# A change to a kernel

A Trainium2 kernel in raw Bass. Each change is traced through the code before it is run; then its result is given, and at the end why.

## The inputs

From the reference program:

~~~python
D_MODEL = 1024
BATCH = 1
SEQ = 512
DEPTH = 1
CHUNK = 64
SGU_BLOCK = 128
D_A = 1024
A_GROUPS = 8
A_GROUP_DIM = D_A // A_GROUPS
D_B = 1024
POOL_WINDOWS = (2, 4, 8, 16)
B_GROUPS = len(POOL_WINDOWS)
B_GROUP_DIM = D_B // B_GROUPS
D_C = 1024
CONV_WIDTH = 3
N_BRANCH = 3
SPLIT_SIZES = (D_A, D_A, D_A, D_B, D_B, D_C, D_C, D_C, D_C, N_BRANCH * D_MODEL)
N_IN = sum(SPLIT_SIZES)
SPLIT_OFFSETS = tuple(int(o) for o in np.cumsum(SPLIT_SIZES)[:-1])
RMS_EPS = 1e-6
LN_EPS = 1e-5
DEPTH_2 = 2
N_EVEN = (DEPTH_2 + 1) // 2
N_ODD = DEPTH_2 // 2
EPS = 1e-6
W_A = 1024
S5_GROUP = 16
S5_GROUPS = W_A // S5_GROUP
S5_STATE = 64
S5_DT_MIN = 1e-3
S5_DT_MAX = 1e-1
W_B = 1024
CONV_K = 31
EV_INNER = W_A + W_B
EV_IN = 2 * W_A + 3 * W_B
GLA_HEADS = 4
GLA_DV = 2048
GLA_DK = GLA_DV // 2
GLA_HK = GLA_DK // GLA_HEADS
GLA_HV = GLA_DV // GLA_HEADS
GLA_LOWRANK = 16
GLA_TAU = 16.0
GLA_CHUNK = 64
OD_IN = 2 * GLA_DK + 2 * GLA_DV + GLA_LOWRANK
_drawn_inputs = setup_inputs
def setup_inputs(seed=0):
    out = dict(first_inputs(seed))
    for name, value in second_inputs(seed + 1).items():
        if name != "x":
            out[name + "_2"] = value
    return out
def setup_inputs(seed=0):
    import zlib
    import numpy as np
    out = dict(_drawn_inputs(seed))
    spreads = {}
    factors = {'sgu_ln_g': 4.017,
     'sgu_ln_b': 8.0,
     'sgu_b': 3.22,
     'pool_b': 8.0,
     'conv_b': 8.0,
     's5_lambda_re_2': 200.0,
     's5_b_glu_2': 8.0,
     'conv_ln_b_2': 3.204,
     's5_lambda_im_2': 28.376,
     's5_log_dt_2': 30.528,
     's5_b_re_2': 38.88,
     's5_b_im_2': 39.656,
     's5_c_re_2': 39.024,
     's5_c_im_2': 38.84}
    for name, (base, spread) in spreads.items():
        noise = np.random.default_rng([zlib.crc32(name.encode()), seed]).standard_normal(out[name].shape)
        drawn = base * np.exp(spread * noise) if base else spread * noise
        out[name] = __import__('jax').numpy.asarray(drawn.astype(out[name].dtype))
    for name, factor in factors.items():
        out[name] = (out[name] * factor).astype(out[name].dtype)
    return out
~~~

## The kernel

This version passes the check below. Parts that the changes do not touch are left out, as marked.

~~~python
from contextlib import ExitStack
import numpy as np
import concourse.bass as bass
from concourse import mybir
F32 = mybir.dt.float32
F32R = mybir.dt.float32r
U32 = mybir.dt.uint32
ALU = mybir.AluOpType
ACT = mybir.ActivationFunctionType
P = 128
SEQ = 512
D = 1024
KT = D // P
TT = SEQ // P
# ... lines 15 to 31 left out
HEADS = 4
HK = 256
HV = 512
# ... lines 35 to 132 left out
V_AT, R_AT, QK_AT = 0, 4, 8
HST = 5
HSEQ_ACT, HSEQ_DVE = 6, 13
def out_at(last):
    return QK_AT if last else QK_AT + 4
def head_base(h):
    return h * HEAD_CHUNKS + (N_STATIC + 4)
def loaded(h, at, last=False):
    before = 16 * transfers(N_STATIC - RING) + 32
    return h * 80 + before + {V_AT: 16, R_AT: 32, QK_AT: 48 if last else 64, QK_AT + 4: 80}[at]
# ... lines 143 to 145 left out
class Order:
    def __init__(self, eng, sem):
        self.eng, self.sem, self.n, self.base = eng, sem, 0, 0
    def inc(self, instruction):
        instruction.then_inc(self.sem, 1)
        self.n += 1
        return self.n
    def wait(self, n=None):
        self.eng.wait_ge(self.sem, self.base + (self.n if n is None else n))
def three_branch_s5_gla_kernel(nc, a, out):
    ctx = ExitStack()
    with ctx:
# ... lines 158 to 178 left out
        YH = put("YH", "YH", [KT, SEQ], F32R)
        YL = put("YL", "YL", [KT, SEQ], F32R)
        ident = put("ident", "ident", [P])
# ... lines 182 to 185 left out
        CH = put("CH", "R1", [KT, PPAD + SEQ])
        U = put("U", "R2", [KT, SEQ])
        X = put("X", "R3", [TT, D])
        WIN = put("WIN", "R3", [3, PPAD + SEQ])
# ... lines 190 to 219 left out
        STAT = put("STAT", "SMALL", [4, 4], skip=272)
        BNA = put("BNA", "SMALL", [4, 2], skip=336)
        EPS = put("EPS", "SMALL", [2], skip=368)
# ... lines 223 to 235 left out
        XST = put("XST", "SMALL", [10, TT])
# ... lines 237 to 250 left out
        S = put("S", "YH", [2, PAIRS, NCH])
# ... lines 252 to 256 left out
        ET = put("ET", "R1", [2, SEQ], skip=12288)
# ... lines 258 to 261 left out
        KE = put("KE", "R4", [2, SEQ], skip=4096)
# ... lines 263 to 268 left out
        RR = put("RR", "R5", [4, SEQ], skip=8192)
# ... lines 270 to 276 left out
        OH = put("OH", "YH", [4, SEQ], F32R)
        OL = put("OL", "YH", [4, SEQ], F32R, skip=8192)
# ... lines 279 to 288 left out
        ON = put("ON", "YL", [TT, HV], skip=8192)
        KX = put("KX", "YL", [2, SEQ], skip=8192)
        QX = put("QX", "YL", [2, SEQ], F32R, skip=12288)
        PS = ctx.enter_context(nc.psum_tensor("PS", [P, 8, NC], F32))
# ... lines 293 to 299 left out
        w_hi, w_lo, weights_used = sem("w_hi"), sem("w_lo"), sem("weights_used")
# ... lines 301 to 333 left out
        e_abs, g_scan, e_q, e_ke, e_d, dec_in, qd_done, kx_done, qx_done = (sem(n) for n in (
            "e_abs", "g_scan", "e_q", "e_ke", "e_d", "dec_in", "qd_done", "kx_done", "qx_done"))
        lr_out, g_out, kt_out, sc_out, d_out, o_out, ot_out = (sem(n) for n in (
            "lr_out", "g_out", "kt_out", "sc_out", "d_out", "o_out", "ot_out"))
        qk_copied, v_copied, r_copied, kt_copied = (sem(n) for n in (
            "qk_copied", "v_copied", "r_copied", "kt_copied"))
        g_read, ats_copied, on_done, y2_add = (sem(n) for n in (
            "g_read", "ats_copied", "on_done", "y2_add"))
        o_sq, o_std, o_f, o_hi, o_lo, rr_in, st_done = (sem(n) for n in (
            "o_sq", "o_std", "o_f", "o_hi", "o_lo", "rr_in", "st_done"))
        y2_zero = sem("y2_zero")
# ... lines 345 to 349 left out
        halves_done, y2_half, yg_done = sem("halves_done"), sem("y2_half"), sem("yg_done")
        def col(name, kt, n=1):
# ... lines 352 to 371 left out
        A, B = [PS[:, 4 + m, :] for m in range(4)], [PS[:, m, :] for m in range(4)]
        def turned_x2(t):
            return PS[:, 2 * (t % 2):2 * (t % 2) + 2, :].rearrange("p b (k n) -> p (b k) n", n=P)
        def tile_of(x, t):
            return x[:, :, t * P:(t + 1) * P]
# ... lines 377 to 379 left out
        def _(sp):
# ... lines 381 to 394 left out
            def halves_out(dst, src, which):
                for g in range(2):
                    half = slice(64 * g, 64 * g + 64)
                    sp.dma_start(dst[half, :, half], src(half)).then_inc(which, 16)
            def chunk(n, src, first=False):
# ... lines 400 to 402 left out
                elif n >= RING:
                    sp.wait_ge(w_lo, n - RING + 1)
# ... lines 405 to 418 left out
            def section(name, src, col0, rows=D):
                n0 = chunks_before(name + ".0")
# ... lines 421 to 428 left out
                with sp.Fori(0, 2) as u:
                    for q in range(per):
                        slot = q % RING
                        sp.wait_ge(w_lo, u * per + (n0 + q - RING + 1))
# ... lines 433 to 519 left out
            def head_chunk(n, j, pieces):
                if summed(N_STATIC - 1) and n is N_STATIC and j < RING:
                    sp.wait_ge(w_neg, n + (j - RING + 1) - SUM_FROM)
                else:
                    sp.wait_ge(w_lo, n + (j - RING + 1))
# ... lines 525 to 529 left out
            def qk_in(n, h):
                for q in range(4):
                    head_chunk(n, q, [(0, HK, in_rows(q, h * HK, HK)), (HK, HK, in_rows(q, h * HK + HEADS * HK, HK))])
# ... lines 533 to 535 left out
            def values_in(n, h):
                for q in range(4):
                    head_chunk(n, V_AT + q, [(0, HV, in_rows(q, h * HV + 2 * HEADS * HK, HV))])
            values_in(N_STATIC, 0)
            gu_rows(0)
            def head(h, last, first=False):
# ... lines 542 to 546 left out
                for q in range(4):
                    head_chunk(n, R_AT + q, [(0, HV, in_rows(q, h * HV + (2 * HEADS * HK + HEADS * HV), HV))])
                if not last:
                    sp.wait_ge(g_out, h + 1)
                    gu_rows(h + 1)
                    qk_in(n + QK_AT, h + 1)
                for u in range(2):
                    for q in range(2):
                        head_chunk(n, out_at(last) + 2 * u + q,
                                   [(0, NC, od_out[bass.ds(h * HV + q * 2 * P, 2 * P), u * NC:(u + 1) * NC])])
            head(0, False, True)
# ... lines 558 to 564 stand in the diff
                sp.dma_start(tokens(out[0])[:, t, :], YO2[:, t, :]).then_inc(fin_out, 16)
            sp.wait_ge(fin_out, 16 * TT)
        @block.gpsimd
        def _(pool):
            seq = Order(pool, pool_seq)
            seq.inc(pool.memset(ident[:, :], 0.0))
            seq.inc(pool.memset(MJ8[:, :, :], 1.0))
            pool.memset(EPS[:, 0:1], RMS_EPS).then_inc(consts, 1)
            pool.memset(EPS[:, 1:2], LN_EPS).then_inc(consts, 1)
            seq.wait()
            pool.affine_select(out=ident[:, :], in_=ident[:, :], compare_op=ALU.not_equal, fill=1.0, base=0,
                               pattern=[[-1, P]], channel_multiplier=1).then_inc(consts, 1)
            seq.inc(pool.affine_select(out=MJ8[:, :, :], in_=MJ8[:, :, :], compare_op=ALU.is_ge, fill=0.0, base=0,
                                       pattern=[[-64, 2], [-16, 4]], channel_multiplier=1))
            seq.wait()
            seq.inc(pool.affine_select(out=MJ8[:, :, :], in_=MJ8[:, :, :], compare_op=ALU.is_ge, fill=0.0, base=15,
# ... lines 581 to 614 left out
            ts(l[K], l[K], ROUND, -1.0, ALU.subtract, ALU.mult)
# ... lines 616 to 754 left out
            pool.memset(MJ8[:, 0, 2:3], 0.0).then_inc(y2_add, 8)
            pool.wait_ge(xn2, 4)
            pool.memset(YO2[:, :, :], 0.0).then_inc(y2_zero, 1)
        @block.scalar
        def _(act):
# ... lines 760 to 765 left out
            def split(count=4):
                for n in range(state["chunk"], min(state["chunk"] + count, N_STATIC)):
# ... lines 768 to 770 left out
                    act.activation(WH[:, n % RING, :, :], WR[:, n % RING, :, :], ACT.Copy).then_inc(w_hi, 1)
                    if summed(n):
                        act.activation(WL[:, n % RING, :, :], WR[:, n % RING, :, :], ACT.Copy, scale=-1.0).then_inc(w_neg, 1)
                state["chunk"] = min(state["chunk"] + count, N_STATIC)
            def rms_tile(x, t, junk, sq, std):
                act.activation(junk, x, ACT.Square, accum_out=STAT[:, 0, t:t + 1]).then_inc(sq, 1)
                act.wait_ge(sq, t + 1)
                act.activation(STAT[:, 1, t:t + 1], STAT[:, 0, t:t + 1], ACT.Sqrt, scale=1.0 / D, bias=EPS[:, 0:1]).then_inc(std, 1)
            def load_sqrt(i=0):
                act.activation(BNA[:, i, 0:1], EPS[:, 0:1], ACT.Sqrt)
            def turned(job, kt0, vec):
                for m in range(4):
                    act.wait_ge(side_done, side_after(job, m + 1))
                    act.activation(HH[:, kt0 + m, :], bank(job, m), ACT.Copy, scale=col(vec, kt0 + m)).then_inc(h_hi, 1)
            def hsplit(n, j0, count, value):
                for j in range(j0, j0 + count):
                    act.wait_ge(w_loaded[j % RING], value)
                    act.wait_ge(weights_used, n + (j - RING + 1))
                    act.activation(WH[:, j % RING, :, :], WR[:, j % RING, :, :], ACT.Copy).then_inc(w_hi, 1)
# ... lines 790 to 811 left out
            def y_halves(ready, count, src, kts):
                for kt in kts:
                    act.wait_ge(ready, count(kt))
                    act.activation(YH[:, kt, :], src(kt), ACT.Copy).then_inc(y_hi, 1)
# ... lines 816 to 821 left out
            for i, n in enumerate((116, 128, 120)):
                act.activation(PRM[:, 128 * i:128 * i + n], bank("params", i)[:, 0:n], ACT.Copy).then_inc(banks_act, 1)
            act.activation(LS[:, 0:3, :].rearrange("p i r -> p (i r)"), bank("params", 3)[:, 0:96], ACT.Copy).then_inc(banks_act, 1)
            act.activation(DCOL[:, :], bank("params", 3)[:, 96:P], ACT.Copy).then_inc(banks_act, 1)
# ... lines 826 to 847 left out
            for i, (lags, sign) in enumerate(((GRE, 1.0), (GNI, -1.0))):
                for m in range(2):
                    for g in range(2):
                        half = slice(64 * g, 64 * g + 64)
                        src = bank("c_t", 2 * (i ^ g) + m).rearrange("p (r g q) -> p r g q", g=2, q=S5_GROUP)
                        act.activation(lags[half, 16 * m:16 * m + 16, 0, :], src[half, :, g, :], ACT.Copy, scale=sign).then_inc(banks_act, 1)
# ... lines 854 to 858 left out
            act.activation(STAT[:, 2, :], BNA[:, :, 1], ACT.Sqrt, bias=EPS[:, 1:2]).then_inc(v_std, 1)
# ... lines 860 to 862 left out
            for m in range(2):
                act.activation(SGWT[:, 4 * m:4 * m + 4, :], bank("sgu_t", m).rearrange("p (g i) -> p g i", g=4),
                               ACT.Copy).then_inc(banks_act, 1)
# ... lines 866 to 870 left out
            def wts_out(i):
                act.wait_ge(side_done, side_after(f"w_t.{i}"))
                for m in range(2):
                    act.activation(WTS[:, 0, 8 * i + 4 * m:8 * i + 4 * m + 4, :].rearrange("p r n -> p (r n)"),
                                   bank(f"w_t.{i}", m), ACT.Copy).then_inc(banks_act, 1)
# ... lines 876 to 882 left out
            for i in range(2):
# ... lines 884 to 886 left out
                for m in range(4):
                    half, r0 = slice(64 * (m % 2), 64 * (m % 2) + 64), 8 * (m // 2)
                    act.activation(KS[half, r0:r0 + 8, :, :], bank(f"k.{i}", m)[half, :].rearrange("p (r l q) -> p r l q", r=8, l=T4),
                                   ACT.Copy).then_inc(banks_act, 1)
# ... lines 891 to 937 left out
            for u in range(2):
                for kt in range(4 * u, 4 * u + 4):
                    act.wait_ge(m_acc, 8 + kt + 1)
                    act.activation(HH[:, kt, :], M[:, kt, :], ACT.Copy).then_inc(h_hi, 1)
# ... lines 942 to 944 left out
            def square(x, junk, row, t, sums):
                act.activation(junk, x, ACT.Square, accum_out=XST[:, row, t:t + 1]).then_inc(sums, 1)
# ... lines 947 to 953 left out
            act.activation(XST[:, 2, :], XST[:, 0, :], ACT.Copy, scale=1.0 / D, bias=RMS_EPS).then_inc(x_base, 1)
            for t in range(TT):
# ... lines 956 to 961 left out
                act.activation(XST[:, 6, t:t + 1], XST[:, 4, t:t + 1], ACT.Identity, scale=RMS_EPS / D,
                               bias=XST[:, 3, t:t + 1]).then_inc(x_left, 1)
# ... lines 964 to 967 left out
                act.activation(XST[:, 7, t:t + 1], XST[:, 5, t:t + 1], ACT.Sqrt, scale=1.0 / D,
                               bias=XST[:, 6, t:t + 1]).then_inc(std2, 1)
                act.activation(XST[:, 8, t:t + 1], XST[:, 4, t:t + 1], ACT.Sqrt, scale=1.0 / D,
                               bias=XST[:, 2, t:t + 1]).then_inc(std1, 1)
# ... lines 972 to 980 left out
            for u in range(2):
# ... lines 982 to 985 left out
                for j in range(T4):
                    act.activation(AS[:, u, :, j, :], bank(f"a_in.{u}", j).rearrange("p (g q) -> p g q", q=S5_GROUP),
                                   ACT.Copy).then_inc(banks_act, 1)
# ... lines 989 to 992 left out
            for i in range(4):
                act.wait_ge(side_done, side_after(f"s5_z.{i}"))
                for m in range(4):
                    r0 = 8 * i + 4 * (m % 2)
                    act.activation(S[:, m // 2, r0:r0 + 4, 1:NCH],
                                   bank(f"s5_z.{i}", m).rearrange("p (r c) -> p r c", c=NCH)[:, :, 0:NCH - 1],
                                   ACT.Copy).then_inc(banks_act, 1)
# ... lines 1000 to 1022 left out
            for i in range(2):
                for m in range(4):
                    act.wait_ge(side_done, side_after(f"y_t.{i}", m + 1))
                    act.activation(YH[:, 4 * i + m, :], bank(f"y_t.{i}", m), ACT.Copy).then_inc(y_hi, 1)
            def ya_halves(kts):
                for kt in kts:
                    act.wait_ge(tmp_free, 24 + kt + 1)
                    act.activation(chunked(HH[:, kt, :], True), YA[:, kt, :].rearrange("p (t c) -> p t c", t=T4), ACT.Copy).then_inc(h_hi, 1)
# ... lines 1031 to 1041 left out
            for kt in range(KT):
                act.wait_ge(z_cent, kt + 1)
                act.activation(SQ[:, kt, :], CP[:, kt, CPAD:], ACT.Square).then_inc(z_sq, 1)
# ... lines 1045 to 1047 left out
            act.activation(RS[:, :], bank("moments", 1), ACT.Sqrt, bias=EPS[:, 0:1]).then_inc(banks_act, 1)
            act.activation(BNA[:, 3, 0:1], EPS[:, 0:1], ACT.Silu)
            def z_silu(kts):
                for kt in kts:
                    act.wait_ge(z_norm, kt + 1)
                    act.activation(CP[:, kt, CPAD:], CP[:, kt, CPAD:], ACT.Silu, scale=col("ln_g2", kt),
                                   bias=col("ln_b2", kt)).then_inc(z_act, 1)
                    act.wait_ge(z_act, kt + 1)
                    act.activation(YH[:, kt, :], CP[:, kt, CPAD:], ACT.Copy).then_inc(y_hi, 1)
# ... lines 1057 to 1063 left out
            for u in range(2):
                if u:
                    split()
                for m in range(4):
                    kt = 4 * u + m
                    act.wait_ge(banks_dve, dve_after(f"pw.{u}", m + 1))
                    act.activation(HH[:, kt, :], BZ[:, kt, :], ACT.Copy).then_inc(h_hi, 1)
# ... lines 1071 to 1080 left out
            def x2_hi(t):
                act.wait_ge(x_turned, t + 1)
                act.activation(tile_of(HH, t), turned_x2(t), ACT.Copy).then_inc(h_hi, 1)
            def values_out(t):
# ... lines 1085 to 1088 left out
                act.activation(V2[:, t, :], A[t], ACT.Copy).then_inc(v_copied, 1)
# ... lines 1090 to 1106 left out
            act.activation(LWH[:, :, 0:LOWRANK], LWR[:, :, :], ACT.Copy).then_inc(lw_hi, 1)
            values_out(2)
            def qk_out(n, banks):
                act.wait_ge(weights_used, n)
                for m in range(4):
                    act.activation(QK[:, m, :], banks[m], ACT.Copy).then_inc(qk_copied, 1)
            junk = [ET[:, 0, :], ET[:, 1, :], KX[:, 0, :], KX[:, 1, :]]
            def head(h, last, first=False):
                n = head_base(h)
                seq.base, seq.n = h * HSEQ_ACT, 0
                if first:
                    hsplit(n, V_AT, 2, loaded(h, V_AT))
                    values_out(TT - 1)
                    hsplit(n, V_AT + 2, 2, loaded(h, V_AT))
                    act.wait_ge(gla_consts, 1)
                    act.wait_ge(lr_out, 1)
                    act.activation(LR[0:LOWRANK, :], B[0][0:LOWRANK, :], ACT.Copy).then_inc(lr_copied, 1)
                else:
                    hsplit(n, V_AT, 4, loaded(h, V_AT))
# ... lines 1126 to 1128 left out
                for m in range(2):
                    seq.wait(m + 1)
                    seq.inc(act.activation(ET[:, m, :], ET[:, m, :], ACT.Exp, scale=-1.0))
                for m in range(2):
                    seq.wait(m + 3)
                    act.activation(ET[:, m, :], ET[:, m, :], ACT.Ln, bias=1.0).then_inc(e_abs, 1)
                act.wait_ge(g_scan, h * 2 + 1)
                act.activation(ET[:, :, :], BC[:, :, :], ACT.Exp, scale=1.0 / GLA_TAU).then_inc(e_q, 1)
                act.activation(DEC[:, :, :], BC[:, :, :].rearrange("p k (c t) -> p k c t", t=CHUNK)[:, :, :, CHUNK - 1],
                               ACT.Exp, scale=1.0 / GLA_TAU).then_inc(dec_in, 1)
                if first:
                    hsplit(n, R_AT, 3, loaded(h, R_AT))
                    qk_out(n + 4, A)
                else:
                    hsplit(n, R_AT, 1, loaded(h, R_AT))
                act.wait_ge(qd_done, h + 1)
                act.activation(ET[:, :, :], BC[:, :, :], ACT.Exp, scale=-1.0 / GLA_TAU).then_inc(e_ke, 1)
                if not first:
                    hsplit(n, R_AT + 1, 2, loaded(h, R_AT))
                act.wait_ge(g_scan, h * 2 + 2)
                act.wait_ge(ke_done, h + 1)
                act.activation(ET[:, :, :], KX[:, :, :], ACT.Exp, scale=1.0 / GLA_TAU).then_inc(e_d, 1)
                hsplit(n, R_AT + 3, 1, loaded(h, R_AT))
                if not first:
                    act.wait_ge(weights_used, n + 4)
                    for m in range(4):
                        act.activation(V2[:, m, :], A[m], ACT.Copy).then_inc(v_copied, 1)
                seq.inc(act.activation(STAT[:, 2, 0:1], EPS[:, 0:1], ACT.Silu))
                hsplit(n, QK_AT, 3, loaded(h, QK_AT, last))
                act.wait_ge(weights_used, n + 8)
                for m in range(2):
                    act.activation(RR[:, m, :], B[m], ACT.Silu).then_inc(r_copied, 1)
                act.wait_ge(kt_out, h + 1)
                for m in range(2):
                    act.activation(KTK[:, 2 * m:2 * m + 2, :, :].rearrange("p t k n -> p (t k n)"),
                                   A[m], ACT.Copy).then_inc(kt_copied, 1)
                for m in range(2, 4):
                    act.activation(RR[:, m, :], B[m], ACT.Silu).then_inc(r_copied, 1)
                seq.wait(5)
                seq.inc(act.activation(STAT[:, 2, 0:1], EPS[:, 0:1], ACT.Sqrt))
                act.wait_ge(ats_copied, h * 5 + 5)
                act.activation(ATSH[:, :, :], ATS[:, :, :], ACT.Copy).then_inc(ats_hi, 1)
                def state_hi(t):
                    act.wait_ge(st_done, h * HST + (2 * t + 1))
                    if t == 2:
                        act.wait_ge(st_lo, h * 3 + 2)
                    act.activation(state_halves(t)[0], ST[:, t % 2, :, :], ACT.Copy).then_inc(st_hi, 1)
# ... lines 1176 to 1199 stand in the diff
            head(0, False, True)
            with act.Fori(1, HEADS - 1) as h:
                head(h, False)
            head(HEADS - 1, True)
            for t in range(TT):
                for u in range(2):
                    act.wait_ge(y2_half, 2 * t + u + 1)
                    act.activation(JUNK2[:, u, :], YO2[:, t, u * NC:(u + 1) * NC], ACT.Square,
                                   accum_out=STAT[:, 2 * u, t:t + 1]).then_inc(sq5, 1)
                    if u == 0:
                        act.wait_ge(sq5, 3 * t + 1)
                        act.activation(STAT[:, 1, t:t + 1], STAT[:, 0, t:t + 1], ACT.Copy, scale=1.0 / D, bias=RMS_EPS).then_inc(sq5, 1)
                act.wait_ge(sq5, 3 * t + 3)
                act.activation(STAT[:, 0, t:t + 1], STAT[:, 2, t:t + 1], ACT.Sqrt, scale=1.0 / D,
                               bias=STAT[:, 1, t:t + 1]).then_inc(std5, 1)
        @block.vector
        def _(dve):
            seq = Order(dve, dve_seq)
            state = {"chunk": 0, "via": 0}
            def split(count=4):
                for n in range(state["chunk"], min(state["chunk"] + count, N_STATIC)):
# ... lines 1221 to 1224 left out
                    dve.tensor_tensor(WL[:, s, :, :], WR[:, s, :, :], WH[:, s, :, :].bitcast(F32),
                                      ALU.subtract).then_inc(w_lo, SUM_TO - SUM_FROM + 1 if n == SUM_TO else 1)
# ... lines 1227 to 1230 left out
            def tile_done(job, t, n0):
                if t < TT - 1:
                    dve.wait_ge(tiles_done, n0 + t + 1)
                else:
                    dve.wait_ge(weights_used, used_after(job))
            def rstd_tile(t):
                seq.inc(dve.reciprocal(STAT[:, 3, t:t + 1], STAT[:, 1, t:t + 1]))
                seq.wait()
            def turned(job, kt0, vec, version):
                for m in range(4):
                    kt = kt0 + m
                    dve.wait_ge(h_hi, 8 * version + kt + 1)
                    dve.scalar_tensor_tensor(HL[:, kt, :], bank(job, m), col(vec, kt), HH[:, kt, :].bitcast(F32),
                                             ALU.mult, ALU.subtract).then_inc(h_lo, 1)
            def hsplit(n, j0, count):
                for j in range(j0, j0 + count):
                    s = j % RING
                    dve.wait_ge(w_hi, n + (j + 1))
                    dve.tensor_tensor(WL[:, s, :, :], WR[:, s, :, :], WH[:, s, :, :].bitcast(F32),
                                      ALU.subtract).then_inc(w_lo, 1)
            def y_low(version, src, kts):
                for kt in kts:
                    dve.wait_ge(y_hi, 8 * version + kt + 1)
                    dve.tensor_tensor(YL[:, kt, :], src(kt), YH[:, kt, :].bitcast(F32), ALU.subtract).then_inc(y_lo, 1)
            def h_low(version, src, kts):
                for kt in kts:
                    dve.wait_ge(h_hi, 8 * version + kt + 1)
                    dve.tensor_tensor(HL[:, kt, :], src(kt), HH[:, kt, :].bitcast(F32), ALU.subtract).then_inc(h_lo, 1)
            def ya_low(kts):
                for kt in kts:
                    dve.wait_ge(h_hi, 24 + kt + 1)
                    dve.tensor_tensor(HL[:, kt, :].rearrange("p (c t) -> p c t", t=T4), chunked(YA[:, kt, :]),
                                      HH[:, kt, :].rearrange("p (c t) -> p c t", t=T4).bitcast(F32), ALU.subtract).then_inc(h_lo, 1)
# ... lines 1264 to 1270 left out
            for t in range(TT):
                dve.wait_ge(std0, t + 1)
                rstd_tile(t)
                dve.tensor_scalar(XN0[:, t, :], X[:, t, :], STAT[:, 3, t:t + 1], None, ALU.mult).then_inc(xn0, 1)
# ... lines 1275 to 1280 left out
            dve.reciprocal(LS[:, 18, :], LS[:, 17, :]).then_inc(lam_rec, 1)
# ... lines 1282 to 1350 left out
            def windows(k):
                w = POOL_WINDOWS[k]
                for kt in (2 * k, 2 * k + 1):
                    dve.wait_ge(banks_act, act_after(f"b_p.{kt // 4}", kt % 4 + 1))
                    src, step = CH[:, kt, :], 1
                    slot = 0
                    while step < w:
                        seq.inc(dve.tensor_tensor(WIN[:, slot, PPAD:], src[:, PPAD:], src[:, PPAD - step:PPAD - step + SEQ], ALU.add))
                        src, slot, step = WIN[:, slot, :], slot ^ 1, 2 * step
# ... lines 1360 to 1509 left out
            def recurrence():
# ... lines 1511 to 1516 left out
                for j in range(SEG_CH - 1):
# ... lines 1518 to 1530 left out
                    last = seq.inc(dve.tensor_tensor(nxt[:, 0:1], nxt[:, 0:1], w2[:, 1:2], ALU.add))
# ... lines 1532 to 1534 left out
                for g in range(1, SEG):
# ... lines 1536 to 1547 left out
                    last = seq.inc(dve.tensor_tensor(nxt[:, 0:1], nxt[:, 0:1], s2[:, 1:2], ALU.add))
# ... lines 1549 to 1601 left out
            for i in range(2):
                for m in range(4):
                    kt = 4 * i + m
                    dve.wait_ge(y_hi, 24 + kt + 1)
                    dve.tensor_tensor(YL[:, kt, :], bank(f"y_t.{i}", m), YH[:, kt, :].bitcast(F32), ALU.subtract).then_inc(y_lo, 1)
# ... lines 1607 to 1685 left out
            def x2_norm(t):
                dve.wait_ge(std4, t + 1)
                rstd_tile(t)
                dve.scalar_tensor_tensor(XN2[:, t, :], X1[:, t, :], STAT[:, 3, t:t + 1], GROW[:, :], ALU.mult, ALU.mult).then_inc(xn2, 1)
            def x2_lo(t):
                dve.wait_ge(h_hi, 40 + t + 1)
                dve.tensor_tensor(tile_of(HL, t), turned_x2(t), tile_of(HH, t).bitcast(F32), ALU.subtract).then_inc(h_lo, 1)
            def values_lo(t):
                dve.wait_ge(v_copied, t + 1)
                dve.tensor_tensor(V2L[:, t, :], A[t], V2[:, t, :].bitcast(F32), ALU.subtract).then_inc(v_lo, 1)
# ... lines 1696 to 1721 left out
            dve.tensor_tensor(LWL[:, :, 0:LOWRANK], LWR[:, :, :], LWH[:, :, 0:LOWRANK].bitcast(F32), ALU.subtract).then_inc(lw_lo, 1)
# ... lines 1723 to 1725 left out
            seq0 = seq.n
            def chunks4(v):
                return v.rearrange("p k (t c i) -> p k t c i", c=2, i=CHUNK)
            def head(h, last, first=False):
# ... lines 1730 to 1734 left out
                for m in range(2):
                    dve.wait_ge(e_abs, h * 2 + (m + 1))
                    dve.scalar_tensor_tensor(ET[:, m, :], B[m], 0.0, ET[:, m, :], ALU.min, ALU.subtract).then_inc(g_read, 1)
# ... lines 1738 to 1740 left out
                if first:
                    hsplit(n, R_AT, 3)
                dve.wait_ge(e_q, h + 1)
                dve.wait_ge(qk_copied, h * 4 + 4)
                dve.scalar_tensor_tensor(QD[:, :, :], QK[:, 0:2, :], float(HK) ** -0.5, ET[:, :, :], ALU.mult, ALU.mult).then_inc(qd_done, 1)
                if not first:
                    hsplit(n, R_AT, 1)
                dve.wait_ge(e_ke, h + 1)
                dve.tensor_tensor(KE[:, :, :], QK[:, 2:4, :], ET[:, :, :], ALU.mult).then_inc(ke_done, 1)
                dve.wait_ge(g_scan, h * 2 + 1)
                b4 = BC[:, :, :].rearrange("p k (c t) -> p (k c) t", t=CHUNK)
                dve.tensor_tensor(KX[:, :, :].rearrange("p k (c t) -> p (k c) t", t=CHUNK),
                                  b4[:, :, CHUNK - 1:CHUNK].to_broadcast([P, 2 * GCH, CHUNK]), b4, ALU.subtract).then_inc(g_scan, 1)
# ... lines 1754 to 1775 left out
                hsplit(n, R_AT + (3 if first else 1), 1 if first else 3)
                for m in range(0 if first else 4):
                    dve.wait_ge(v_copied, h * 4 + (m + 1))
                    dve.tensor_tensor(V2L[:, m, :], A[m], V2[:, m, :].bitcast(F32), ALU.subtract).then_inc(v_lo, 1)
                seq.wait(5)
                if last:
                    seq.inc(dve.memset(BNA[:, 0, 0:1], 0.0))
                    dve.memset(BNA[:, 1, 0:1], 0.0).then_inc(qx_done, 1)
                else:
                    seq.inc(dve.tensor_copy(QX[:, :, :], QXF[:, :, :]))
                    seq.wait(12)
                    dve.tensor_tensor(QXL[:, :, :], QXF[:, :, :], QX[:, :, :].bitcast(F32), ALU.subtract).then_inc(qx_done, 1)
                hsplit(n, QK_AT, 3)
                def scale_rr(m):
                    dve.wait_ge(r_copied, h * 4 + (m + 1))
                    dve.tensor_scalar(RR[:, m, :], RR[:, m, :], col("gla_norm_g", m), None, ALU.mult).then_inc(rr_in, 1)
                for m in range(2):
                    dve.wait_ge(kt_copied, h * 2 + (m + 1))
                    dve.tensor_tensor(KTKL[:, 2 * m:2 * m + 2, :, :].rearrange("p t k n -> p (t k n)"), A[m],
                                      KTK[:, 2 * m:2 * m + 2, :, :].rearrange("p t k n -> p (t k n)").bitcast(F32),
                                      ALU.subtract).then_inc(kt_lo, 1)
                dve.wait_ge(sc_out, h + 1)
                scale_rr(0)
                for t in range(TT):
                    dve.copy_predicated(ATS[:, t, :], CMASK[:, :].bitcast(U32), A[2][:, t * P:(t + 1) * P]).then_inc(ats_copied, 1)
# ... lines 1801 to 1806 stand in the diff
                    dve.wait_ge(d_out, h * 3 + (t + 1))
                    delta = PS[:, 2 * (t % 2):2 + 2 * (t % 2), :]
                    if t == 0:
                        dve.tensor_copy(ST[:, 0, :, :], delta).then_inc(st_done, 1)
                        return
                    dve.wait_ge(st_done, h * HST + (2 * t - 1))
                    if t == 2:
                        dve.wait_ge(o_out, h * 4 + 2) if last else dve.wait_ge(st_lo, h * 3 + 1)
                    for k in range(2):
                        dve.scalar_tensor_tensor(ST[:, t % 2, k, :], ST[:, (t - 1) % 2, k, :], DD[:, k, t:t + 1], delta[:, k, :],
                                                 ALU.mult, ALU.add).then_inc(st_done, 1)
                def state_lo(t):
                    hi, lo = state_halves(t)
                    dve.wait_ge(st_hi, h * 3 + (t + 1))
                    dve.tensor_tensor(lo, ST[:, t % 2, :, :], hi.bitcast(F32), ALU.subtract).then_inc(st_lo, 1)
# ... lines 1822 to 1835 stand in the diff
                    state_lo(2)
                    hsplit(n, QK_AT + 3, 1)
                dve.wait_ge(o_std, h + 1)
                seq.inc(dve.reciprocal(STAT[:, 3, :], STAT[:, 1, :]))
                seq.wait()
                for m in range(TT):
                    dve.tensor_scalar(ON[:, m, :], A[m], STAT[:, 3, m:m + 1], None, ALU.mult).then_inc(on_done, 1)
                if not last:
                    hsplit(n, out_at(last), 2)
                dve.wait_ge(rr_in, h * 4 + 4)
                for m in range(5):
                    if m < 4:
                        dve.wait_ge(ot_out, h * 4 + (m + 1))
                        dve.tensor_tensor(RR[:, m, :], A[m], RR[:, m, :], ALU.mult).then_inc(o_f, 1)
                    if m:
                        dve.wait_ge(o_hi, h * 4 + m)
                        dve.tensor_tensor(OL[:, m - 1, :], RR[:, m - 1, :], OH[:, m - 1, :].bitcast(F32), ALU.subtract).then_inc(o_lo, 1)
                if not last:
                    hsplit(n, out_at(last) + 2, 2)
                dve.wait_ge(y2_zero, 1)
                dve.wait_ge(y2_add, h * 8 + 8)
                for u in range(0 if last else 2):
                    if u:
                        hsplit(n, HEAD_CHUNKS + V_AT, 2)
                    dve.wait_ge(weights_used, n + (out_at(last) + 2 * (u + 1)))
                    for t in range(TT):
                        dve.tensor_tensor(YO2[:, t, u * NC:(u + 1) * NC], (A, B)[u][t], YO2[:, t, u * NC:(u + 1) * NC],
                                          ALU.add).then_inc(y2_add, 1)
                assert seq.n == HSEQ_DVE
            head(0, False, True)
# ... lines 1866 to 1872 stand in the diff
                                  ALU.add).then_inc(y2_half, 1)
            def weigh(t, u):
                dve.wait_ge(y2_half, 2 * t + u + 1)
                dve.tensor_tensor(YG2[:, t, u * NC:(u + 1) * NC], YO2[:, t, u * NC:(u + 1) * NC], PROW1[:, u * NC:(u + 1) * NC],
                                  ALU.mult).then_inc(yg_done, 1)
            def last_norm(t):
                dve.wait_ge(std5, t + 1)
                seq.inc(dve.reciprocal(STAT[:, 3, t:t + 1], STAT[:, 0, t:t + 1]))
                seq.wait()
                dve.wait_ge(yg_done, 2 * t + 2)
                dve.scalar_tensor_tensor(YO2[:, t, :], YG2[:, t, :], STAT[:, 3, t:t + 1], X1[:, t, :], ALU.mult, ALU.add).then_inc(fin, 1)
# ... lines 1884 to 1892 left out
        def _(pe):
# ... lines 1894 to 1917 left out
            def low_ready(n):
                if summed(n):
                    pe.wait_ge(w_summed[n % RING], 16 * transfers(n, SUM_FROM))
                else:
                    pe.wait_ge(w_lo, n + 1)
            def unit(n0, out_banks, acts, kt_ready, rows, tok=None, slot0=0, per=4, chunks=None, bank_ready=None,
                     by_tile=False, before_tile=None):
                if by_tile:
                    for m in range(4):
                        if before_tile:
                            before_tile(m)
                        for q in range(4):
                            if m == 0:
                                low_ready(n0 + q)
                            for kk in range(2):
                                kt = 2 * q + kk
                                if m == 0:
                                    kt_ready(kt)
                                for i, (wi, ai) in enumerate(halves):
                                    mm = pe.matmul(out_banks[m], tok(acts(kt)[ai], m), (WH, WL)[wi][:, q, kk, :],
# ... lines 1938 to 1964 left out
            def acts_of(hi, lo):
                return lambda kt: (hi[:, kt, :], lo[:, kt, :])
# ... lines 1967 to 2001 left out
            pe.transpose(bank("params", 3)[:, 0:P], PRL[:, :], ident[:, :]).then_inc(side_done, 1)
# ... lines 2003 to 2140 left out
            def turn_x2(t):
# ... lines 2142 to 2146 left out
                for kt in range(KT):
                    mm = pe.transpose(turned_x2(t)[:, kt, :], XN2[:, t, kt * P:(kt + 1) * P], ident[:, :])
# ... lines 2149 to 2153 left out
                pe.wait_ge(banks_dve, dve_after("ev_b.1", t + 1))
                pe.wait_ge(h_lo, 40 + t + 1)
            free("ev_b.1")
            unit(chunks_before("ev_b.1"), [bank("ev_b.1", m) for m in range(4)], H, nowait, True, tile, by_tile=True,
                 before_tile=lambda m: turn_x2(0) if m == TT - 1 else None)
            turn_x2(1)
            unit(N_STATIC, A, H, nowait, True, tile, by_tile=True, before_tile=first_values)
            pe.wait_ge(lw_lo, 1)
            for kt in range(KT):
                for i, (wi, ai) in enumerate(halves):
# ... lines 2164 to 2186 stand in the diff
                    unit(n + V_AT, A, H, nowait, False, chunks=(0,), bank_ready=lambda m: pe.wait_ge(v_lo, m + 1))
                    pe.wait_ge(lr_copied, 1)
                else:
                    unit(n + V_AT, A, H, nowait, True, tile, chunks=(0,), bank_ready=lambda m: pe.wait_ge(y2_add, h * 8 + (m + 1)))
                    pe.wait_ge(y2_add, h * 8 + 6)
                    pe.wait_ge(qk_copied, h * 4 + 2)
                pe.wait_ge(gu_in, h * 32 + 32)
                for m in range(2):
                    mm = pe.matmul(B[m], GU[0:LOWRANK + 1, m * P:(m + 1) * P], LR[0:LOWRANK + 1, :], start=True, stop=True)
                mm.then_inc(g_out, 1)
                if first:
                    unit(n + V_AT, A, H, nowait, False, chunks=(1, 2, 3))
                else:
                    unit(n + V_AT, A, H, nowait, True, tile, chunks=(1, 2, 3))
                    pe.wait_ge(qk_copied, h * 4 + 4)
                    pe.wait_ge(y2_add, h * 8 + 8)
# ... lines 2203 to 2205 left out
                if first:
                    pe.wait_ge(qk_copied, 4)
                pe.wait_ge(kx_done, h + 1)
                for t in range(TT):
                    for k in range(2):
                        mm = pe.transpose(A[t // 2][:, ((t % 2) * 2 + k) * P:((t % 2) * 2 + k + 1) * P],
                                          KX[:, k, t * P:(t + 1) * P], ident[:, :])
                mm.then_inc(kt_out, 1)
                for t in range(TT):
                    for k in range(2):
                        pe.matmul(A[2][:, t * P:(t + 1) * P], KE[:, k, t * P:(t + 1) * P], QD[:, k, t * P:(t + 1) * P],
                                  start=(k == 0), stop=(k == 1))
                for t in range(TT):
                    for k in range(2):
                        mm = pe.matmul(A[3][0:CHUNK, t * CHUNK:(t + 1) * CHUNK], KD1[:, k, t, :],
                                       QD[:, k, t * P + CHUNK:(t + 1) * P], start=(k == 0), stop=(k == 1))
                mm.then_inc(sc_out, 1)
# ... lines 2223 to 2231 left out
                def from_state(t):
                    for k in range(2):
                        q = slice(t * P, (t + 1) * P)
                        if last:
                            mm = pe.matmul(A[t], QXF[:, k, q], ST[:, (t - 1) % 2, k, :], start=False, stop=(k == 1),
                                           skip_group_check=True)
                        else:
                            hi, lo = state_halves(t - 1)
                            mm = product(A[t], (QX[:, k, q], QXL[:, k, q]), (hi[:, k, :], lo[:, k, :]), False, k == 1)
                    mm.then_inc(o_out, 1)
                pe.wait_ge(r_copied, h * 4 + 2)
                pe.wait_ge(kt_lo, h * 2 + 2)
                delta(0)
                pe.wait_ge(r_copied, h * 4 + 4)
                delta(1)
                pe.wait_ge(ats_lo, h + 1)
                for t in range(TT):
                    mm = product(A[t], (ATSH[:, t, :], ATSL[:, t, :]), (V2[:, t, :], V2L[:, t, :]), True, t == 0)
                    if t == 0:
                        mm.then_inc(o_out, 1)
                pe.wait_ge(st_done, h * HST + 1)
# ... lines 2253 to 2261 stand in the diff
                        from_state(t)
                    pe.wait_ge(st_done, h * HST + HST)
                    unit(n + QK_AT, B, H, nowait, False, chunks=(0,))
                    pe.wait_ge(st_lo, h * 3 + 3)
                    from_state(TT - 1)
                    unit(n + QK_AT, B, H, nowait, False, chunks=(1,))
                pe.wait_ge(on_done, h * 4 + 4)
                for m in range(4):
                    for t in range(TT):
                        mm = pe.transpose(A[m][:, t * P:(t + 1) * P], ON[:, t, m * P:(m + 1) * P], ident[:, :])
                    mm.then_inc(ot_out, 1)
                if not last:
# ... lines 2274 to 2284 stand in the diff
            head(0, False, True)
            with pe.Fori(1, HEADS - 1) as h:
                head(h, False)
            head(HEADS - 1, True)
def kernel(**inputs):
    import numpy as _np
    import concourse.bacc as _bacc
    from concourse import mybir as _mybir
    from concourse.bass_utils import run_bass_kernel_spmd as _run
    nc = _bacc.Bacc("TRN2", target_bir_lowering=False, num_devices=1)
# ... lines 2295 to 2303 left out
~~~

## The check

Each version is built for the chip and then run in the instruction-level simulator with its race detector on. The run must end, and the outputs must be finite and agree with the reference within bounds. A version can fail by a data race, a semaphore race, a deadlock, NaN or inf, wrong values, a read of memory that it has not written, or a refusal by the build. The simulator fills memory that was never written with NaN and refuses most reads of bytes that still belong to an earlier tile.

## Change 1, to the kernel above

~~~diff
--- before.py
+++ after.py
@@ -558,7 +558,8 @@
             with sp.Fori(1, HEADS - 1) as h:
                 head(h, False)
             head(HEADS - 1, True)
-            sp.wait_ge(ot_out, 4 * HEADS)
+            sp.wait_ge(sc_out, HEADS)
+            sp.wait_ge(qx_done, HEADS)
             sp.dma_start(PROW1[:, :], a["norm_post_2"][1:2, :].broadcast_to([P, D])).then_inc(prow1_in, 16)
             for t in range(TT):
                 sp.wait_ge(fin, t + 1)
@@ -1176,24 +1177,39 @@
                 def square(m):
                     act.wait_ge(o_out, h * 4 + (m + 1))
                     act.activation(junk[m], A[m], ACT.Square, accum_out=STAT[:, 0, m:m + 1]).then_inc(o_sq, 1)
+                def out_hi(which):
+                    act.wait_ge(o_f, h * 4 + (which + 1))
+                    part = tile_of(OH, which), tile_of(RR, which)
+                    if not last:
+                        part = OH[:, which, :], RR[:, which, :]
+                    act.activation(part[0], part[1], ACT.Copy).then_inc(o_hi, 1)
                 if last:
                     hsplit(n, QK_AT + 3, 1, loaded(h, QK_AT, last))
-                    square(0)
-                else:
-                    state_hi(0)
-                    state_hi(1)
-                    square(0)
-                    state_hi(2)
-                    hsplit(n, QK_AT + 3, 1, loaded(h, QK_AT, last))
+                    def norm(t):
+                        square(t)
+                        act.wait_ge(o_sq, h * 4 + (t + 1))
+                        act.activation(STAT[:, 1, t:t + 1], STAT[:, 0, t:t + 1], ACT.Sqrt, scale=1.0 / HV,
+                                       bias=EPS[:, 0:1]).then_inc(o_std, 1)
+                    norm(0)
+                    norm(1)
+                    out_hi(0)
+                    norm(2)
+                    norm(3)
+                    for t in range(1, TT):
+                        out_hi(t)
+                    return
+                state_hi(0)
+                state_hi(1)
+                square(0)
+                state_hi(2)
+                hsplit(n, QK_AT + 3, 1, loaded(h, QK_AT, last))
                 for m in range(1, 4):
                     square(m)
                 act.wait_ge(o_sq, h * 4 + 4)
                 act.activation(STAT[:, 1, :], STAT[:, 0, :], ACT.Sqrt, scale=1.0 / HV, bias=EPS[:, 0:1]).then_inc(o_std, 1)
-                if not last:
-                    hsplit(n, out_at(last), 2, loaded(h, out_at(last)))
+                hsplit(n, out_at(last), 2, loaded(h, out_at(last)))
                 for m in range(4):
-                    act.wait_ge(o_f, h * 4 + (m + 1))
-                    act.activation(OH[:, m, :], RR[:, m, :], ACT.Copy).then_inc(o_hi, 1)
+                    out_hi(m)
                 if not last:
                     qk_out(n + 12, B)
                     hsplit(n, out_at(last) + 2, 2, loaded(h, out_at(last)))
@@ -1801,6 +1817,7 @@
                 dve.wait_ge(ats_copied, h * 5 + 4)
                 dve.tensor_copy(ATS[0:CHUNK, :, CHUNK:P],
                                 A[3][0:CHUNK, 0:TT * CHUNK].rearrange("p (t i) -> p t i", i=CHUNK)).then_inc(ats_copied, 1)
+                scale_rr(1)
                 dve.wait_ge(ats_hi, h + 1)
                 dve.tensor_tensor(ATSL[:, :, :], ATS[:, :, :], ATSH[:, :, :].bitcast(F32), ALU.subtract).then_inc(ats_lo, 1)
                 def state_new(t):
@@ -1822,14 +1839,40 @@
                 state_new(0)
                 state_new(1)
                 if last:
-                    for m in range(1, 4):
+                    for m in range(2, 4):
                         scale_rr(m)
+                    def norm(t):
+                        dve.wait_ge(o_std, h + t + 1)
+                        seq.inc(dve.reciprocal(STAT[:, 3, t:t + 1], STAT[:, 1, t:t + 1]))
+                        seq.wait()
+                        dve.tensor_scalar(ON[:, t, :], A[t], STAT[:, 3, t:t + 1], None, ALU.mult).then_inc(on_done, 1)
+                    def gated(t):
+                        dve.wait_ge(ot_out, h * 4 + (t + 1))
+                        dve.tensor_tensor(tile_of(RR, t), A[t].rearrange("p (m i) -> p m i", i=P), tile_of(RR, t), ALU.mult).then_inc(o_f, 1)
+                    def out_lo(t):
+                        dve.wait_ge(o_hi, h * 4 + (t + 1))
+                        dve.tensor_tensor(tile_of(OL, t), tile_of(RR, t), tile_of(OH, t).bitcast(F32), ALU.subtract).then_inc(o_lo, 1)
+                    norm(0)
+                    state_new(2)
+                    dve.wait_ge(rr_in, h * 4 + 4)
+                    gated(0)
+                    norm(1)
+                    out_lo(0)
                     hsplit(n, QK_AT + 3, 1)
-                    state_new(2)
+                    gated(1)
+                    norm(2)
+                    norm(3)
+                    out_lo(1)
+                    gated(2)
+                    gated(3)
+                    out_lo(2)
+                    out_lo(3)
+                    dve.wait_ge(y2_zero, 1)
+                    dve.wait_ge(y2_add, h * 8 + 8)
+                    return
                 else:
                     state_lo(0)
                     state_lo(1)
-                    scale_rr(1)
                     scale_rr(2)
                     state_new(2)
                     scale_rr(3)
@@ -1866,7 +1909,7 @@
             with dve.Fori(1, HEADS - 1) as h:
                 head(h, False)
             head(HEADS - 1, True)
-            seq.base, seq.n = 0, seq0 + HEADS * HSEQ_DVE
+            seq.base, seq.n = 0, seq.base + seq.n
             def last_add(t, u):
                 dve.wait_ge(halves_done, 2 * t + u + 1)
                 dve.tensor_tensor(YO2[:, t, u * NC:(u + 1) * NC], (B, A)[u][t], YO2[:, t, u * NC:(u + 1) * NC],
@@ -2164,23 +2207,14 @@
                     mm = pe.matmul(B[0], (LWH, LWL)[wi][:, kt, :], (HH, HL)[ai][:, kt, :],
                                    start=(kt == 0 and i == 0), stop=(kt == KT - 1 and i == 2))
             mm.then_inc(lr_out, 1)
-            def out_by_tile(n0, acts, kt_ready):
-                def step(t, u, kt):
+            def out_tile(n0, acts, t, u):
+                for kt in range(4):
+                    if t == 0 and kt % 2 == 0:
+                        pe.wait_ge(w_lo, n0 + (2 * u + kt // 2 + 1))
                     for i, (wi, ai) in enumerate(halves):
                         mm = pe.matmul((B, A)[u][t], tile(acts(kt)[ai], t), (WH, WL)[wi][:, 2 * u + kt // 2, kt % 2, :],
                                        start=(kt == 0 and i == 0), stop=(kt == 3 and i == 2))
-                    if kt == 3:
-                        mm.then_inc(halves_done, 1)
-                for kt in range(4):
-                    kt_ready(kt)
-                    for u in range(2):
-                        if kt % 2 == 0:
-                            pe.wait_ge(w_lo, n0 + (2 * u + kt // 2 + 1))
-                        step(0, u, kt)
-                for t in range(1, TT):
-                    for u in range(2):
-                        for kt in range(4):
-                            step(t, u, kt)
+                mm.then_inc(halves_done, 1)
             def head(h, last, first=False):
                 n = head_base(h)
                 if first:
@@ -2253,9 +2287,27 @@
                 delta(2)
                 pe.wait_ge(qx_done, h + 1)
                 if last:
+                    O = acts_of(OH, OL)
+                    def turn_out(t):
+                        pe.wait_ge(on_done, h * 4 + (t + 1))
+                        for m in range(4):
+                            mm = pe.transpose(A[t][:, m * P:(m + 1) * P], ON[:, t, m * P:(m + 1) * P], ident[:, :])
+                        mm.then_inc(ot_out, 1)
                     for t in range(1, TT):
                         pe.wait_ge(st_done, h * HST + (2 * t - 1))
                         from_state(t)
+                        if t == 1:
+                            turn_out(0)
+                    turn_out(1)
+                    pe.wait_ge(st_done, h * HST + HST)
+                    for t in range(TT):
+                        pe.wait_ge(o_lo, h * 4 + (t + 1))
+                        for u in range(2):
+                            out_tile(n + out_at(last), O, t, u)
+                            if t == u == 0:
+                                turn_out(2)
+                                turn_out(3)
+                    return
                 else:
                     for t in range(1, TT - 1):
                         pe.wait_ge(st_lo, h * 3 + t)
@@ -2274,11 +2326,7 @@
                     unit(n + QK_AT, B, H, nowait, False, chunks=(2, 3))
                 O = acts_of(OH, OL)
                 o_ready = lambda kt: pe.wait_ge(o_lo, h * 4 + (kt + 1))
-                free_b = None if last else lambda m: pe.wait_ge(qk_copied, h * 4 + (4 + m + 1))
-                if last:
-                    pe.wait_ge(st_done, h * HST + HST)
-                    out_by_tile(n + out_at(last), O, o_ready)
-                    return
+                free_b = lambda m: pe.wait_ge(qk_copied, h * 4 + (4 + m + 1))
                 unit(n + out_at(last), A, O, o_ready, True, tile, slot0=0, per=2,
                      bank_ready=lambda m: pe.wait_ge(o_f, h * 4 + (m + 1)))
                 unit(n + (out_at(last) + 2), B, O, nowait, True, tile, slot0=2, per=2, bank_ready=free_b)
~~~

### Trace

1. The diff, in order.
 - SP: the PROW1 load now waits for `sc_out` and `qx_done`, no longer `ot_out`.
 - ACT, last head: `out_hi` is introduced. Square and Sqrt run per token tile (`norm(t)`), with `out_hi(0)` between `norm(1)` and `norm(2)`. These touch junk, STAT, OH, `o_sq`, `o_std`, `o_hi`.
 - DVE, all heads: `scale_rr(1)` moves ahead of the `ats_hi` wait.
 - DVE, last head: `norm`, `gated` and `out_lo` run per tile over ON, RR, OL, STAT[3].
 - DVE tail: `seq.base, seq.n = 0, seq.base + seq.n`.
 - PE: `out_tile` replaces `out_by_tile`. `turn_out(t)` transposes into A[t], and `turn_out(0)` is placed between `from_state` calls. The last head returns early.

2. SP. `sc_out` ≥ 4 and `qx_done` ≥ 4 both come from the last head: PE posts `mm.then_inc(sc_out, 1)`, and DVE posts `qx_done` on the memset of BNA. Both counts are reachable. PROW1's placement is left out, so whether the earlier load overwrites live bytes cannot be decided here.

3. Moved `scale_rr(1)`. It waits for `r_copied` h*4+2. ACT posts that from the `RR[:, m, :], B[m]` loop for m in 0..1, before its `kt_out` wait, and DVE has already passed `kt_copied` by then. `rr_in` still reaches h*4+4 in every head. No cycle arises.

4. Semaphore values in the last head, h=3. Heads 0 to 2 each add one to `o_std`, giving 3. DVE `norm(t)` waits h+t+1 = 4, 5, 6, 7, and ACT posts one per tile. `o_sq` waits are 13 to 16, `o_f` and `o_hi` 13 to 16, `ot_out` 13 to 16. Each count is posted by one engine in order, so no other increment can meet these waits.

5. Deadlock question.
 - PE runs from_state(1), turn_out(0), from_state(2), from_state(3), turn_out(1).
 - DVE runs norm(0), state_new(2), gated(0), norm(1), out_lo(0), hsplit, gated(1), norm(2), norm(3).
 - ACT runs norm(0), norm(1), out_hi(0), norm(2), norm(3).
 - turn_out(0) needs DVE norm(0), which needs ACT norm(0), which needs `o_out` 13, posted by the t==0 product.
 - from_state(3) needs `st_done` 20, posted by state_new(2), which needs only `o_out` 14, `d_out` 12 and earlier `st_done`.
 - gated(1) needs turn_out(1), which needs DVE norm(1), which needs ACT norm(1) on `o_out` 14.
 - turn_out(2) and turn_out(3) come after out_tile(0,0), which needs `o_lo` 13, posted by out_lo(0).
 The chain runs through to the end.

6. PSUM banks.
 - turn_out(0) overwrites A[0] after `on_done` 13. ACT's Square and DVE's scale of A[0] both precede that increment.
 - out_tile(0,0) writes B[0], which held delta(2). The wait `st_done, h * HST + HST` covers its reader, state_new(2).
 - out_tile(t,1) writes A[t] after `o_lo` h*4+t+1, which DVE posts after gated(t) has read A[t].
 - A[2] and A[3] are transposed after `on_done` 15 and 16.
 All are ordered by semaphores, and each accumulation group writes the bank alone.

7. Layout. A[t][:, m*P:] holds the transpose of `ON[:, t, m*P:...]`, so rows are value dims of block m and columns are tokens of tile t. `rearrange("p (m i) -> p m i")` against `tile_of(RR, t)` has shape [128, 4, 128] on both sides. out_tile takes `tile(acts(kt)[ai], t)`, the same slice of OH and OL. Weight slots are 2u + kt//2, and the `w_lo` waits are n0+1 to n0+4. The values agree.

8. SBUF. The old last head squared all four tiles, then posted a single `o_std`, then wrote ON. The new one interleaves them, so the scratch of Square needs checking: `junk = [ET[:, 0, :], ET[:, 1, :], KX[:, 0, :], KX[:, 1, :]]`. KX is `put("KX", "YL", [2, SEQ], skip=8192)` and ON is `put("ON", "YL", [TT, HV], skip=8192)`. Rows are 512 × 4 = 2048 bytes in both. Hence junk[2] = YL bytes 8192..10239 = ON[:, 0, :], and junk[3] = YL bytes 10240..12287 = ON[:, 1, :].

9. Does Square of tile 2 destroy ON tile 0? ACT's square(2) waits for `o_out` 15, posted by the last matmul of from_state(2). PE issued turn_out(0) before that. The Trainium skill's TensorE page states that matmuls start and complete in program order. So the transposes of ON[:, 0, :] are finished, and with them DVE's write before `on_done` 13. The line `if t == 1: turn_out(0)` closes this one.

10. Does Square of tile 3 meet ON tile 1? square(3) waits for `o_out` 16, posted by from_state(3). PE issues turn_out(1) after from_state(3), so `o_out` 16 says nothing about turn_out(1) having read ON[:, 1, :].

11. The other possible edge is from DVE. ACT's last wait on DVE before square(3) is `o_f` 13 in out_hi(0), posted by gated(0). DVE norm(1), which writes ON[:, 1, :], is the instruction group after gated(0). from_state(3) depends on state_new(2), also before gated(0). `o_sq` waits inside ACT's norm are ACT's own. So no wait places square(3) after DVE norm(1), or after PE's turn_out(1).

12. The reverse edge: DVE norm(1) waits for `o_std` 5, posted by ACT norm(1), which precedes square(3). Nothing puts DVE norm(1) after square(3) either. Two unordered accesses follow: ACT writes YL 10240..12287 while DVE writes and PE reads the same bytes. If Square lands after the scale but before the transpose, tile 1 becomes squares. Lines 1126 to 1128 are left out, but printed `square(m)` still uses `junk[m]`.

13. Remaining places. STAT columns are written per tile by ACT and read after `o_std`. DVE's reciprocal is followed by `seq.wait()`. out_lo(t) reads RR after `o_hi`, which follows gated(t) through `o_f`. The tail's `seq.base + seq.n` matches the increments actually made despite the early return. ON[:, 2:4, :] lies over QX, which the last head does not write. Where QXF lies is left out.

14. Forecast: control flow runs through and counts hold, but ACT's Square of tile 3 into KX[:, 1, :] is unordered with ON[:, 1, :] on DVE and PE. The missing edge exists on every schedule, so the race detector should report it; wrong values would only be possible.

Verdict before the run: it fails with a data race (chance of passing: 4 in 100).

### Result

The version failed with a data race.

~~~text
RaceCondition: Single-core race (core 0)
WRITE(KX_168) without proper synchronization with prior op READ(ON_167) which is PE instruction #7162, but this WRITE is only synchronized with PE instructions through #7161.
Prior Instruction I-13696 :  PE Matmult wait:S[on_done]>=14 out=[dt.float32@PS_set+2560:[[4096, 128], [1, 128]]] in=[dt.float32@ident_56_set:[[128, 128], [1, 128]], dt.float32@ON_167_set+512:[[2048, 128], [1, 128]]] start_tensor_calc=True stop_tensor_calc=True is_transpose=True tile_size=(128, 128) tile_position=(0, 0) 
Current Instruction I-3493 : ACT Activation wait:S[o_out]>=16 out=[dt.float32@KX_168_set+512:[[1024, 128], [1, 512]], dt.float32@STAT_95_set+3:[[16, 128], [1, 1]]] in=[dt.float32@PS_set+3584:[[4096, 128], [1, 512]], 0, 1, 0] func=ActivationFunctionType.Square  update:S[o_sq]++1
~~~

## Trying a fix

Steps 8 and 10 to 12 found it: the write is square(3) into `KX_168_set+512`, gated by `o_out` 16. PE #7162, waiting for `on_done` 14, is turn_out(1)'s first transpose reading `ON_167_set+512`. The last head's squares need scratch outside ON; ET serves, since norm(t) waits for each Square.

~~~diff
--- before.py
+++ after.py
@@ -1177,5 +1177,5 @@
                 def square(m):
                     act.wait_ge(o_out, h * 4 + (m + 1))
-                    act.activation(junk[m], A[m], ACT.Square, accum_out=STAT[:, 0, m:m + 1]).then_inc(o_sq, 1)
+                    act.activation(junk[m % 2 if last else m], A[m], ACT.Square, accum_out=STAT[:, 0, m:m + 1]).then_inc(o_sq, 1)
                 def out_hi(which):
                     act.wait_ge(o_f, h * 4 + (which + 1))
~~~

In the last head squares 2 and 3 now reuse ET[:, 0, :] and ET[:, 1, :]; ACT has already waited for `o_sq` 13 and 14, so those rewrites are ordered, and no Square touches ON. Counts and space stay as they were. The risk is a tenant of R1 or an early PROW1 load over ET, whose placement is left out, but squares 0 and 1 wrote ET without a report. A later fault may still be hidden. Chance of passing: 85 in 100.

The patched version passed the check.

The pass confirms that scratch outside ON removes the reported race, and no other fault stopped the run; the patched version was not run on a chip. The patch cures the fault: Squares 2 and 3 of the last head write ET, reuse is covered by the `o_sq` waits already in `norm(t)`, and no wait is added. The per-tile interleaving stays whole. That early PROW1 load and ET do not collide was open in the forecast, since their placement is partly left out; the passing check reports no conflict.

## Why change 1 failed

The rule comes from the code: scratch that shares bytes with a result must be ordered before the result's first write or after its last reader, or have bytes of its own. Before the change the last head wrote ON only after all four Squares, through the single `o_std`, and that order kept the writes to `junk[2]` and `junk[3]` ahead of ON. The Trainium skill's overview has the engines independent and ordered only by semaphores, so a chip could transpose squares in place of normalised values (not run).

The trace in hindsight. Steps 8, 10 and 11 decided it, and they hold. The `on_done` 14 of the message is the wait of `turn_out(1)`, a count that the trace did not write out. Recounted and agreeing: `st_done` 20, `o_std` 4 to 7, bytes 10240..12287. The "needs only" of step 5 is too narrow: DVE runs norm(0) before state_new(2), so state_new(2) also comes after `o_std` 4. The chain still runs through.

The DVE write of ON[:, 1, :] in step 12 is a second pair, which the message does not name; the patched version has neither. The check of the patched version reports nothing on the two points left open, PROW1 in step 2 and QXF in step 13; that speaks for the simulator only. The claim of step 13 that the tail "matches the increments actually made" rests on the left-out start of DVE `head`, where `seq.base` is likely set.

To carry over. When a phase is split per tile so that a result is written before the last tile's scratch is used, resolve each scratch's region and offset, and check that the scratch write is ordered either before the aliased tile is written or after all of that tile's writers and readers. A wait on the preceding matmul alone may give neither.
